# A change to a kernel

A Trainium2 kernel in raw Bass. Each change is traced through the code before it is run; then its result is given, and at the end why.

## The inputs

From the reference program:

~~~python
D_MODEL = 1024
BATCH = 1
SEQ = 1024
DEPTH = 1
DEC_BATCH = 8
DEC_SEQ = 4
PAST_LEN = 2048
PAGE_SIZE = 128
D_MIX = D_MODEL
D_A = D_MIX // 2
N_BLK_A = 8
BLK_W_A = D_A // N_BLK_A
CONV_W = 4
RG_C = 8.0
D_B = D_MIX - D_A
HEAD_DIM = 64
N_HEADS_B = D_B // HEAD_DIM
DILATED_CFG = ((128, 1), (512, 4), (2048, 16))
WIN_MAX = max(w for w, _ in DILATED_CFG)
Q_BLK = 128
ROPE_THETA = 10000.0
N_GROUPS = 4
N_EXP_PER_GROUP = 4
N_EXPERTS = N_GROUPS * N_EXP_PER_GROUP
TOP_K_INNER = 2
D_EXPERT = 512
DN_ALPHA = (2.0 * DEPTH) ** 0.25
DN_BETA = (8.0 * DEPTH) ** -0.25
LN_EPS = 1e-5
NEG_INF = -1e30
kernel_name = "hymba_rglru_dilated_hmoe_step"
F32 = jnp.float32
~~~

The reference program's inputs, by name, type and shape:

~~~text
x_prompt: float32 [1, 1024, 1024]
x_sample: float32 [8, 4, 1024]
state_conv: float32 [8, 3, 512]
state_rglru: float32 [8, 512]
cache_win_k: float32 [8, 2048, 8, 64]
cache_win_v: float32 [8, 2048, 8, 64]
c_prompt: float32 [1, 1024]
c_sample: float32 [8, 1024]
w_ada: float32 [1024, 6144]
b_ada: float32 [6144]
w_in: float32 [1024, 2560]
conv_w: float32 [4, 512]
conv_b: float32 [512]
w_rg_a: float32 [8, 64, 64]
b_rg_a: float32 [8, 64]
w_rg_x: float32 [8, 64, 64]
b_rg_x: float32 [8, 64]
rg_lambda: float32 [512]
g_norm_a: float32 [512]
g_norm_b: float32 [512]
w_out: float32 [1024, 1024]
ln1_g: float32 [1024]
ln1_b: float32 [1024]
w_router_group: float32 [1024, 4]
b_router_group: float32 [4]
w_router_expert: float32 [4, 1024, 4]
b_router_expert: float32 [4, 4]
w_exp_gate: float32 [16, 1024, 512]
w_exp_up: float32 [16, 1024, 512]
w_exp_down: float32 [16, 512, 1024]
ln2_g: float32 [1024]
ln2_b: float32 [1024]
~~~

## The kernel

This version passes the check below. Parts that the changes do not touch are left out, as marked.

~~~python
import math
from contextlib import ExitStack
import numpy as np
import concourse.bass as bass
from concourse import mybir
F32 = mybir.dt.float32
F32R = mybir.dt.float32r
I32 = mybir.dt.int32
ALU = mybir.AluOpType
ACT = mybir.ActivationFunctionType
X = mybir.AxisListType.X
P = 128
D = 1024
KD = D // P
SEQ = 1024
NT = SEQ // P
B = 8
TS = 4
NS = B * TS
TOK = SEQ + NS
DA = 512
CT = DA // P
DB = 512
# ... lines 24 to 26 left out
PAST = 2048
NMOD = 6
NSEQ = 1 + B
MW = 512
QUAD = 4
# ... lines 32 to 44 left out
NEAR = 512
FARM = (PAST - NEAR) // 16
SKEYS = NEAR + TS * FARM + NS
def aligned(offset):
    return (offset + 31) // 32 * 32
def ds(a, n):
    return bass.ds(a, n)
class Sem:
    def __init__(self, sem, unit=1, credit=0):
        self.sem, self.unit, self.credit = sem, unit, credit
    def at(self, events):
        value = (events + self.credit) * self.unit
        assert not isinstance(value, int) or value > 0, "no wait is needed here"
        return value
# ... lines 59 to 71 left out
        self.outer, self.per = self.base + self.n, per
# ... lines 73 to 77 left out
def block_semaphores(nc, ctx):
    taken = []
    def new(name):
        taken.append(nc.alloc_semaphore(name))
# ... lines 82 to 87 left out
def program(nc, a, out, dram):
    ctx = ExitStack()
    with ctx:
        def alloc(c):
            return lambda name, shape, dt=F32: c.enter_context(nc.sbuf_tensor(name, shape, dt))
        sb = alloc(ctx)
# ... lines 94 to 102 stand in the diff
            sbl = alloc(late)
            at_a = aligned(nc.sbuf_base)
            gelu_in = sbl("gelu_in", [P, CT, TOK])
            ssq = sbl("ssq", [P, NT + 1, CT])
            with ExitStack() as c2:
                sb2 = alloc(c2)
                at_q = aligned(nc.sbuf_base)
                qT = sb2("qT", [P, PAIRS, TOK])
                kT = sb2("kT", [P, PAIRS, TOK])
                at_v = aligned(nc.sbuf_base)
                v = sb2("v", [P, NT + 1, DB])
                front(nc, a, out, dram, ident, cols, silu, gelu_in, ssq, qT, kT, v, at_q, at_v, s_cache)
                at_b = aligned(nc.sbuf_base)
# ... lines 116 to 121 stand in the diff
                         for n, at in (("yah", at_q), ("ybh", at_q + 4 * CT * TOK), ("yal", at_a), ("ybl", at_b))}
                sampling(nc, a, ident, qT, kT, v, gelu_in, ybT, ssq, at_v, split, ring0, s_ring0, s_wo)
                mixing(nc, a, out, dram, ident, cols, gelu_in, ybT, ssq, logits, at_v, split, ring0, s_wo, s_rows)
        with ExitStack() as c4:
            sb4 = alloc(c4)
            route = {
                "w": sb4("w12", [P, 2, NT + 1]),
                "slot": sb4("slot_i", [P, 2, NT + 1], I32),
                "expert": sb4("expert_i", [1, SLOT_TILES], I32),
                "end": sb4("end_i", [1, NE], I32),
# ... lines 132 to 137 stand in the diff
                ew = {
                    "gate": sb5("e_wg", [P, KD, FE]),
                    "up": sb5("e_wu", [P, KD, FE]),
                    "down": sb5("e_wd", [P, KF, D]),
                    "s_gate": Sem(new_sem("e_wgate"), 16),
# ... lines 143 to 150 stand in the diff
    RING, RAW = 6, 2
    PIECE = 4 * P * KD
    NSR = B * (CONVW - 1) + B
    NTAIL = B * TS + (CONVW - 1) + 1 + B
# ... lines 155 to 158 left out
    HALF = MW // 2
# ... lines 160 to 166 left out
    with ExitStack() as ctx:
        new_sem = block_semaphores(nc, ctx)
        sb = lambda n, s, dt=F32: ctx.enter_context(nc.sbuf_tensor(n, s, dt))
        ps = lambda n, s: ctx.enter_context(nc.psum_tensor(n, s, F32))
        place = lambda n, s, offset: nc.alloc_sbuf_tensor_at(n, s, F32, offset=offset)
        S = lambda n, unit=1: Sem(new_sem(n), unit)
# ... lines 173 to 202 left out
        rows = place("rows", [40, P], at_wl + 5 * PIECE + 3072)
        mod = place("mod", [P, 2, HALF], at_wl + 3 * PIECE)
        slot = lambda i: at_q + 4 * TOK * i
# ... lines 206 to 215 left out
        s_x = [S(f"n_x{i}", 16) for i in range(4)]
        s_ak = [[S(f"n_a{h}{k}", 16) for k in range(KD)] for h in range(2)]
        s_rows = S("n_rows", 16)
# ... lines 219 to 234 left out
        s_mm = S("n_mm")
# ... lines 236 to 377 left out
        def _(pe):
# ... lines 379 to 387 left out
            def modulate(h, k):
                pe.wait_ge(s_ak[h][k].sem, s_ak[h][k].at(1))
                if h == 1 and k == 0:
                    pe.wait_ge(s_mod.sem, s_mod.at(1))
                for j in range(QUAD):
                    last = nc.tensor.matmul(psQ[QROWS * j:QROWS * (j + 1), 0:HALF], cT[:, k, :], wada[h][k][:, j * HALF:(j + 1) * HALF],
                                            start=(k == 0), stop=(k == KD - 1))
                last.then_inc(s_mm.sem, s_mm.unit)
# ... lines 396 to 706 left out
        def _(v):
# ... lines 708 to 819 left out
            v.wait_ge(s_bias.sem, s_bias.at(QUAD))
            v.wait_ge(s_xe.sem, s_xe.at(NTT))
            v.wait_ge(s_xv.sem, s_xv.at(NTT))
            for h in range(2):
                v.wait_ge(s_mm.sem, s_mm.at(KD * (h + 1)))
                nc.vector.tensor_tensor(mod[:, h, :], psQ[:, 0:HALF], bias[:, h, :], ALU.add).then_inc(s_mod.sem, s_mod.unit)
# ... lines 826 to 879 left out
def attention(nc, a, out, dram, ident, silu, qT, kT, v_all, ybT, ring0, s_ring0):
    FIRST = 2 * D // MW
    GROUPS = (NMOD * D // MW - FIRST) // QUAD
    RING = 4
    STEPS = PAIRS * NT
    PIECES = GROUPS * KD
    assert STEPS == 2 * PIECES
    HALF = 4
    with ExitStack() as ctx:
        new_sem = block_semaphores(nc, ctx)
        sb = lambda n, s, dt=F32: ctx.enter_context(nc.sbuf_tensor(n, s, dt))
        ps = lambda n, s: ctx.enter_context(nc.psum_tensor(n, s, F32))
        S = lambda n, unit=1: Sem(new_sem(n), unit)
# ... lines 893 to 899 left out
        rden = sb("rden", [P, 2, 2])
        psS = ps("a_psS", [P, 2, 2, 512])
# ... lines 902 to 908 stand in the diff
        s_in = S("a_in", 16)
        s_cp = S("a_cp", 16)
        s_cT = S("a_cT")
        s_mw = [S(f"a_mw{p}", 16) for p in range(RING)]
        s_mb = S("a_mb", 16)
        s_mz = S("a_mz")
        s_mm = S("a_mm")
# ... lines 916 to 930 left out
        rows = [divmod(s, NT) for s in range(STEPS)]
        chunks = [(t + HALF) // HALF for _, t in rows]
# ... lines 933 to 935 left out
        cv = a["cache_win_v"].rearrange("b s h d -> b s (h d)")
        ok, ov = (out[n].rearrange("b s h d -> b s (h d)") for n in ("k_s", "v_s"))
        def width(t, c):
            return min(HALF, t + 1 - HALF * c)
        @block.sync
        def _(sp):
# ... lines 942 to 947 stand in the diff
                if n >= RING:
                    sp.wait_ge(s_mm.sem, s_mm.at(n - RING + 1))
                at = (FIRST + QUAD * g) * MW
                sp.dma_start(wring[:, n % RING, :], w_ada[:, k, at:at + QUAD * MW]).then_inc(s_mw[n % RING].sem, s_mw[n % RING].unit)
                if n < GROUPS:
# ... lines 953 to 964 stand in the diff
        @block.gpsimd
        def _(pool):
# ... lines 967 to 971 left out
        def _(pe):
            def scores(s):
                p, t = rows[s]
# ... lines 975 to 995 left out
            def turn_divisor(s):
                pe.wait_ge(s_rb.sem, s_rb.at(s + 1))
                nc.tensor.transpose(psY[:, 1, :], rB[:, s % 2, :, :].rearrange("p h d -> p (h d)"), ident[:, :]).then_inc(s_rt.sem, s_rt.unit)
# ... lines 999 to 1009 left out
            def modulate(n):
                g, k = divmod(n, KD)
                pe.wait_ge(s_mw[n % RING].sem, s_mw[n % RING].at(n // RING + 1))
                if k == 0 and g > 0:
                    pe.wait_ge(s_me.sem, s_me.at(g))
                for j in range(QUAD):
                    last = nc.tensor.matmul(psM[QROWS * j:QROWS * (j + 1), :], cT[:, k, :], wring[:, n % RING, j * MW:(j + 1) * MW],
                                            start=(k == 0), stop=(k == KD - 1))
                last.then_inc(s_mm.sem, s_mm.unit)
            scores(0)
            scores(1)
            pe.wait_ge(s_cT.sem, s_cT.at(2))
# ... lines 1022 to 1029 stand in the diff
                    turn_divisor(s - 1)
                if chunks[s] == 2:
# ... lines 1032 to 1035 left out
        def _(v):
            def mask(s, c):
                p, t = rows[s]
# ... lines 1039 to 1064 left out
            def spread(s):
# ... lines 1066 to 1068 left out
                nc.vector.tensor_copy(rB[:, s % 2, :, :], rden[:, s % 2, :].unsqueeze(2).to_broadcast([P, 2, HD])).then_inc(s_rb.sem, s_rb.unit)
# ... lines 1070 to 1077 left out
            for s in range(STEPS):
# ... lines 1079 to 1084 left out
                    write(s - 1)
                if s + 2 < STEPS and chunks[s + 2] == 2:
# ... lines 1087 to 1094 stand in the diff
            write(STEPS - 1)
        @block.scalar
        def _(act):
            def exponential(s, hh):
                t = rows[s][1]
# ... lines 1100 to 1108 left out
            def copy_even(s, c):
# ... lines 1110 to 1114 left out
                nc.scalar.copy(pT[:, s % 2, 0, HALF * c:HALF * c + m, :], psT[:, 0, 0:m, :]).then_inc(s_tc[0].sem, s_tc[0].unit)
            def divisor(s):
# ... lines 1117 to 1119 left out
                nc.scalar.copy(rD[:, s % 2, :], psY[:, 1, :]).then_inc(s_rc.sem, s_rc.unit)
# ... lines 1121 to 1133 left out
            for g in range(GROUPS):
                act.wait_ge(s_me.sem, s_me.at(g + 1))
                for j in range(QUAD):
                    at = (FIRST + QUAD * g + j) * MW
                    act.dma_start(dram["mod"][:, at:at + MW], mod[QROWS * j:QROWS * j + NSEQ, g, :]).then_inc(s_mo.sem, s_mo.unit)
            act.wait_ge(s_mo.sem, s_mo.at(GROUPS * QUAD))
def sampling(nc, a, ident, qT, kT, v_all, ya, ybT, ssq, at_v, split, ring0, s_ring0, s_wo):
    G = B // 4
    KT_ = 8
    RING = 10
    PIECES = 8 * 2 * G
    NPC = 4 * 2 * G
    NW = 4
    with ExitStack() as ctx:
        new_sem = block_semaphores(nc, ctx)
        sb = lambda n, s, dt=F32: ctx.enter_context(nc.sbuf_tensor(n, s, dt))
# ... lines 1150 to 1156 stand in the diff
        kTs = sb("s_kTs", [P, 2, 4, PAIRS, P])
        qz = sb("s_qz", [P, B, PAIRS, NS])
        kown = sb("s_kown", [P, PAIRS, NS])
        bias = sb("s_bias", [P, SKEYS])
        lg = sb("s_lg", [P, SKEYS])
        pT = sb("s_pT", [P, KT_ + 1, P])
        own = sb("s_own", [P, DB])
        om = sb("s_om", [P, DB])
# ... lines 1165 to 1173 left out
        psS = ps("s_psS", [P, 2, 512])
        psP = ps("s_psP", [P, 4, P])
# ... lines 1176 to 1182 stand in the diff
        s_tp = S("s_tp")
        s_ka = S("s_ka")
# ... lines 1185 to 1187 left out
        s_lg = S("s_slg")
# ... lines 1189 to 1193 left out
        s_r = S("s_r")
# ... lines 1195 to 1212 left out
        near = [P] * 4 + [FARM] * 4
        at = [0, P, 2 * P, 3 * P] + [NEAR + FARM * i for i in range(4)]
# ... lines 1215 to 1221 stand in the diff
            kind, rest = divmod(n, NPC)
            g, h, c = rest // 8, rest // 4 % 2, rest % 4
# ... lines 1224 to 1226 left out
        def rows_of(n):
            kind, rest = divmod(n, NPC)
            return a[("cache_win_k", "cache_win_v")[kind]][4 * (rest // 8) + rest % 4].rearrange("s h d -> s (h d)")
        @block.sync
        def _(sp):
            sp.dma_start(bias[:, :], a["k_sbias"][:, 0, :]).then_inc(s_b.sem, s_b.unit)
            def load(n):
                if n >= RING:
                    s, value = consumed(n - RING)
                    sp.wait_ge(s.sem, s.at(value))
                if n // 4 % 2 == 0:
# ... lines 1238 to 1244 stand in the diff
                if n == 18:
                    sp.wait_ge(s_lg.sem, s_lg.at(1))
# ... lines 1247 to 1263 left out
        def _(pe):
            def turn(u, h):
# ... lines 1266 to 1270 left out
                for cc in range(2):
                    piece = k_piece(g, i // 4, 2 * h + cc)
                    if i % 4 == 0:
                        pe.wait_ge(s_ring[piece % RING].sem, s_ring[piece % RING].at(piece // RING + 1))
# ... lines 1275 to 1277 left out
            def scores(u):
# ... lines 1279 to 1283 left out
                if i == 0 and g >= 1:
                    pe.wait_ge(s_lg.sem, s_lg.at(g))
# ... lines 1286 to 1313 left out
            def values(g, part):
                if part == 0:
                    pe.wait_ge(s_pc.sem, s_pc.at(3 * g + 3))
                    if g >= 1:
                        pe.wait_ge(s_lg.sem, s_lg.at(2))
                for i in range(4) if part == 0 else range(4, KT_ + 1):
                    for c in range(4):
                        if i < KT_:
                            piece = v_piece(g, i // 4, c)
                            if i % 4 == 0:
                                pe.wait_ge(s_ring[piece % RING].sem, s_ring[piece % RING].at(piece // RING + 1))
# ... lines 1325 to 1333 left out
            def select(g):
                pe.wait_ge(s_om.sem, s_om.at(g + 1))
                pe.wait_ge(s_in.sem, s_in.at(2))
                pe.wait_ge(s_lg.sem, s_lg.at(G))
# ... lines 1338 to 1382 left out
        def _(act):
# ... lines 1384 to 1413 left out
            nc.scalar.copy(weights[1][0:FARM, 4:8, :], turn_to[1][1][0:FARM, :, :]).then_inc(s_pc.sem, s_pc.unit)
# ... lines 1415 to 1417 left out
        def _(v):
# ... lines 1419 to 1425 left out
            def mask(g):
# ... lines 1427 to 1430 left out
                nc.vector.tensor_tensor_reduce(
                    out=lg[:, :], in0=psS[:, :, :].rearrange("p a n -> p (a n)")[:, 0:SKEYS], in1=bias[:, :],
                    scale=-0.125, scalar=3e38, op0=ALU.add, op1=ALU.min, accum_out=mn[:, g:g + 1]).then_inc(s_lg.sem, s_lg.unit)
# ... lines 1434 to 1455 left out
            def diagonal(x):
# ... lines 1457 to 1459 left out
                nc.vector.tensor_tensor(dg[:, :, :], ident[:, :].unsqueeze(1).to_broadcast([P, NT, P]),
                                        rab[:, x, :].unsqueeze(2).to_broadcast([P, NT, P]), ALU.mult).then_inc(s_dg.sem, s_dg.unit)
# ... lines 1462 to 1472 left out
            def weigh(g):
                nc.vector.reciprocal(rden[:, g:g + 1], den[:, g:g + 1]).then_inc(s_r.sem, s_r.unit)
                v.wait_ge(s_r.sem, s_r.at(g + 1))
# ... lines 1476 to 1531 left out
def mixing(nc, a, out, dram, ident, cols, ya, ybT, ssq, logits, at_v, split, ring0, s_wo, s_rows):
# ... lines 1533 to 1535 left out
    with ExitStack() as ctx:
        new_sem = block_semaphores(nc, ctx)
        sb = lambda n, s, dt=F32: ctx.enter_context(nc.sbuf_tensor(n, s, dt))
        ps = lambda n, s: ctx.enter_context(nc.psum_tensor(n, s, F32))
        place = lambda n, s, offset, dt=F32: nc.alloc_sbuf_tensor_at(n, s, dt, offset=offset)
        S = lambda n, unit=1: Sem(new_sem(n), unit)
# ... lines 1542 to 1549 stand in the diff
        woh = sb("x_woh", [P, KD, D], F32R)
        u2 = place("x_u2", [P, 2, D], at_v)
        u2T = place("x_u2T", [P, KD, P], at_v + 8 * D)
        zz = place("x_zz", [P, D], at_v + 12 * D)
        lt = place("x_lt", [P, P], at_v + 16 * D)
# ... lines 1555 to 1567 stand in the diff
        dq = place("x_dq", [NS, 2, NS], at_v + 16 * D + 1536)
        half = sb("x_half", [NS, 2])
# ... lines 1570 to 1578 left out
        s_gt = S("x_gt", 16)
        s_cq = S("x_cq", 16)
        s_x = [S(f"x_xt{p}", 16) for p in range(2)]
# ... lines 1582 to 1595 left out
        s_mm = S("x_mm")
# ... lines 1597 to 1614 left out
        s_r = S("x_r")
# ... lines 1616 to 1618 left out
        modrow = dram["mod"]
# ... lines 1620 to 1627 left out
        def _(sp):
# ... lines 1629 to 1631 left out
            def load(t):
                if t >= 2:
                    sp.wait_ge(s_z.sem, s_z.at(t - 1))
                sp.dma_start(xt[0:rows_of(t), t % 2, :], xp[t * P:(t + 1) * P, :] if t < NT else xsm).then_inc(s_x[t % 2].sem, s_x[t % 2].unit)
            def store(t):
                n = rows_of(t)
                sp.wait_ge(s_u2.sem, s_u2.at(t + 1))
                sp.dma_start(dram["u2"][t * P:t * P + n, :], u2[0:n, t % 2, :]).then_inc(s_o2[t % 2].sem, s_o2[t % 2].unit)
# ... lines 1640 to 1643 left out
                sp.dma_start(dram["x1"][t * P:t * P + n, :], x1[0:n, t % 2, :]).then_inc(s_o1[t % 2].sem, s_o1[t % 2].unit)
# ... lines 1645 to 1648 left out
            sp.dma_start(lnb[:, :], a["ln1_b"].rearrange("(o n) -> o n", o=1).to_broadcast([P, D])).then_inc(s_g[1].sem, s_g[1].unit)
            sp.dma_start(mods["sh2"][:, :], prompt_mod("sh2")).then_inc(s_g[2].sem, s_g[2].unit)
            sp.dma_start(lng[:, :], a["ln1_g"].rearrange("(o n) -> o n", o=1).to_broadcast([P, D])).then_inc(s_g[3].sem, s_g[3].unit)
            sp.dma_start(mods["gt1"][:, :], prompt_mod("gt1")).then_inc(s_gt.sem, s_gt.unit)
# ... lines 1653 to 1658 left out
            sp.dma_start(br[:, 0:NG], a["b_router_group"].rearrange("(o n) -> o n", o=1).to_broadcast([P, NG])).then_inc(s_c.sem, s_c.unit)
            sp.dma_start(br[:, NG:], a["b_router_expert"].rearrange("(o g) e -> o (g e)", o=1).to_broadcast([P, NE])).then_inc(s_c.sem, s_c.unit)
            for k, j in names.items():
                for b in range(B):
                    sp.dma_start(modq[k][TS * b:TS * (b + 1), :], modrow[1 + b:2 + b, j * D:(j + 1) * D].to_broadcast([TS, D])).then_inc(s_cq.sem, s_cq.unit)
# ... lines 1664 to 1668 left out
        def _(pool):
            nc.gpsimd.memset(half[:, :], -0.5).then_inc(s_z0.sem, s_z0.unit)
            nc.gpsimd.memset(logits[:, NT, :], 0.0).then_inc(s_z0.sem, s_z0.unit)
# ... lines 1672 to 1679 left out
            for t in range(NT):
# ... lines 1681 to 1684 left out
                nc.gpsimd.tensor_tensor(x1[0:n, par, :], z[0:n, par, :], lng[0:n, :], ALU.mult).then_inc(s_gain.sem, s_gain.unit)
                pool.wait_ge(s_gain.sem, s_gain.at(t + 1))
                nc.gpsimd.tensor_tensor(x1[0:n, par, :], x1[0:n, par, :], lnb[0:n, :], ALU.add).then_inc(s_x1.sem, s_x1.unit)
        @block.vector
        def _(v):
# ... lines 1690 to 1748 left out
            def offset(t):
# ... lines 1750 to 1754 left out
            def modulate(t):
                n, par = rows_of(t), t % 2
                m = mods if t < NT else modq
                v.wait_ge(s_n.sem, s_n.at(t + 1))
                if t >= 2:
                    v.wait_ge(s_o2[par].sem, s_o2[par].at(t // 2))
                    v.wait_ge(s_ut.sem, s_ut.at(t - 1))
                st.link(nc.vector.tensor_tensor(u2[0:n, par, :], z[0:n, par, :], m["sc2"][0:n, :], ALU.mult))
                nc.vector.tensor_tensor(u2[0:n, par, :], u2[0:n, par, :], m["sh2"][0:n, :], ALU.add).then_inc(s_u2.sem, s_u2.unit)
            def route(t):
# ... lines 1765 to 1925 left out
def routing(nc, a, ident, logits, route, ew, new_sem, sb, at_early, psW, psC, psI):
    NTT = NT + 1
    S = lambda n, unit=1, credit=0: Sem(new_sem(n), unit, credit)
    spot = [at_early]
    def early(name, shape, dt=F32):
        at, spot[0] = spot[0], aligned(spot[0] + 4 * math.prod(shape[1:]))
        return nc.alloc_sbuf_tensor_at(name, shape, dt, offset=at)
    table = sb("table", [P, ROUTE])
    at, taken = {}, 0
    for name, wide_ in ROUTE_PARTS:
        at[name] = table[:, taken:taken + wide_]
        taken += wide_
    at_tiles = sum(n for _, n in ROUTE_PARTS[:5])
    ranks, valid, before, iota = at["ranks"], at["valid"], at["before"], at["iota"]
# ... lines 1940 to 1965 left out
    slot = early("slot_f", [P, 2, NTT])
# ... lines 1967 to 1989 left out
    def load(sp):
        sp.dma_start(table[:, :], a["k_route"]).then_inc(s_in.sem, s_in.unit)
        for name in ("gate", "up"):
            sp.dma_start(ew[name][:, :, :], a[f"w_exp_{name}"][0, :, :].rearrange("(k p) f -> p k f", p=P)).then_inc(ew[f"s_{name}"].sem, 16)
    def tokens(pool):
        pool.wait_ge(s_slot.sem, s_slot.at(1))
        for k in range(2):
# ... lines 1997 to 1999 left out
            nc.gpsimd.tensor_tensor(token_at[:, k, :, :], in_tile[:, k, :, :],
                                    tokid.unsqueeze(2).to_broadcast([P, NTT, SLOT_TILES]), ALU.mult).then_inc(s_tok.sem, s_tok.unit)
# ... lines 2002 to 2006 left out
    def sums(pe):
# ... lines 2008 to 2011 left out
        for k in range(2):
            pe.wait_ge(s_row.sem, s_row.at(k + 1))
            pe.wait_ge(s_tok.sem, s_tok.at(k + 1))
            for t in range(NTT):
                rows = P if t < NT else NS
# ... lines 2017 to 2019 left out
    def slots(v):
# ... lines 2021 to 2060 left out
        nc.vector.tensor_tensor(both[:, :, :], both[:, :, :], valid.unsqueeze(2).to_broadcast([P, NTT, NE]), ALU.mult).then_inc(s_m.sem, s_m.unit)
# ... lines 2062 to 2087 left out
        for k in range(2):
            nc.vector.tensor_tensor(row_hot[:, k, :, :], iota.unsqueeze(1).to_broadcast([P, NTT, P]),
                                    row_of[:, k, :].unsqueeze(2).to_broadcast([P, NTT, P]), ALU.is_equal).then_inc(s_row.sem, s_row.unit)
        st.after(nc.vector.tensor_copy(route["slot"][:, :, :], slot[:, :, :]))
# ... lines 2092 to 2095 left out
        st.link(nc.vector.tensor_copy(route["expert"][:, :], ekr[0:1, :]))
        st.link(nc.vector.tensor_copy(route["end"][:, :], end[0:1, :]))
# ... lines 2098 to 2100 left out
        st.link(nc.vector.tensor_copy(route["pairs"][:, :], npair[:, :]))
        v.sem_inc(s_ready.sem, s_ready.unit)
# ... lines 2103 to 2109 stand in the diff
        ps = lambda n, s: ctx.enter_context(nc.psum_tensor(n, s, F32))
        S = lambda n, unit=1, credit=0: Sem(new_sem(n), unit, credit)
        s_pass = new_sem("e_pass")
        s_gu_w, s_d_w = {n: ew[f"s_{n}"] for n in ("gate", "up")}, ew["s_d"]
        H_, L_ = 0, 1
        w = {n: [sb(f"e_{n}{p}", [P, KD, FE], F32R) for p in "hl"] for n in ("gate", "up")}
        at_down = aligned(nc.sbuf_base)
# ... lines 2117 to 2131 left out
        s_x = [S(f"e_x{p}", 16) for p in range(2)]
# ... lines 2133 to 2154 left out
        load_routes, place_tokens, exponentials, sums, slots, s_ready, s_list = routing(
            nc, a, ident, logits, route, ew, new_sem, sb, at_down, tile_expert(psY[:, 0, :]), tile_expert(psY[:, 1, :]), psH[:, 0, 0:SLOT_TILES])
# ... lines 2157 to 2173 left out
        def _(sp):
            def load_gate_up(e):
                for name, split in (("gate", GUC // 2), ("up", GUC)):
                    sp.wait_ge(s_wl.sem, s_wl.at(GUC * (e - 1) + split))
                    sp.dma_start(ew[name][:, :, :], a[f"w_exp_{name}"][ds(e, 1), :, :].rearrange("o (k p) f -> p (o k) f", p=P)).then_inc(s_gu_w[name].sem, s_gu_w[name].unit)
            def load_down(e):
                if not isinstance(e, int) or e >= 1:
# ... lines 2181 to 2189 stand in the diff
            load_down(NE - 1)
            sp.wait_ge(s_ready.sem, s_ready.at(1))
            n = sp.value_load(route["pairs"][0:1, 0:1], min_val=FULL, max_val=PAIRED)
            sp.wait_ge(s_zero.sem, s_zero.at(1))
            with sp.Fori(FULL + 1, PAIRED + 1) as i:
                with sp.If(i > n):
                    for par in range(2):
                        for half in range(2):
                            sp.dma_start(dram["y"][ds((2 * i + par) * P, P), half * 512:(half + 1) * 512], zero[:, :]).then_inc(s_un.sem, s_un.unit)
# ... lines 2199 to 2202 left out
        def _(act):
            def split(e, t, name):
# ... lines 2205 to 2208 left out
                for k in range(0, KD, 2):
                    nc.scalar.copy(w[name][H_][:, k:k + 2, :], ew[name][:, k:k + 2, :]).then_inc(s_wh.sem, s_wh.unit)
            def split_down(e, t):
# ... lines 2212 to 2214 left out
                for k in range(KF):
                    nc.scalar.copy(w["down"][H_][:, k, :], ew["down"][:, k, :]).then_inc(s_dh.sem, s_dh.unit)
            def x_half(t, par, half):
                act.wait_ge(s_t.sem, s_t.at(2 * t + half + 1))
                act.wait_ge(s_up.sem, s_up.at(t - 1))
                nc.scalar.copy(xT[H_][:, par, 4 * half:4 * half + 4, :], psT[:, :, :]).then_inc(s_xh.sem, s_xh.unit)
# ... lines 2221 to 2224 left out
            def hidden(t, par):
                act.wait_ge(s_ht.sem, s_ht.at(t + 1))
                act.wait_ge(s_dn.sem, s_dn.at(2 * (t - 1)))
                nc.scalar.copy(hT[H_][:, par, :, :], psH[:, :, :]).then_inc(s_hh.sem, s_hh.unit)
            def y_half(t, half):
                act.wait_ge(s_dn.sem, s_dn.at(2 * t + half + 1))
                act.wait_ge(s_o[half].sem, s_o[half].at(t))
                nc.scalar.copy(y[:, half, :], psY[:, half, :]).then_inc(s_y.sem, s_y.unit)
                act.wait_ge(s_y.sem, s_y.at(2 * t + half + 1))
                act.dma_start(dram["y"][ds(t * P, P), half * 512:(half + 1) * 512], y[:, half, :]).then_inc(s_o[half].sem, s_o[half].unit)
            def pair(t0):
                for par in range(2):
# ... lines 2237 to 2242 left out
                    x_half(t + 2, par, 0)
                    when_new(act, t + 2, split, "gate")
                    x_half(t + 2, par, 1)
                    when_new(act, t + 2, split, "up")
                    when_new(act, t + 1, split_down)
            exponentials(act)
            split(0, 0, "gate")
# ... lines 2250 to 2261 stand in the diff
            hidden(t, 0)
            gate_tanh(t + 1, 1)
# ... lines 2264 to 2275 left out
        def _(pool):
# ... lines 2277 to 2283 left out
            def fetch(t, par):
                pool.wait_ge(s_t.sem, s_t.at(2 * (t - 1)))
                nc.gpsimd.tensor_copy(ids[:, par:par + 1], route["ids"][:, ds(t, 1)]).then_inc(s_id.sem, s_id.unit)
                pool.wait_ge(s_id.sem, s_id.at(t + 1))
                pool.sem_inc(s_pass, 1)
                nc.gpsimd.indirect_dma_start(
                    out=xg[:, par, :], out_offset=None, in_=dram["u2"],
                    in_offset=bass.IndirectOffsetOnAxis(ap=ids[:, par:par + 1], axis=0)).then_inc(s_x[par].sem, s_x[par].unit)
# ... lines 2292 to 2294 left out
            for rows in s_rows["x1"], s_rows["u2"]:
                pool.wait_ge(rows[0].sem, rows[0].at(NT // 2 + 1))
                pool.wait_ge(rows[1].sem, rows[1].at(NT // 2))
# ... lines 2298 to 2304 left out
        def _(v):
            def rest(e, t, name):
                first = GUC // 2 if name == "up" else 0
                for i in range(GUC // 2):
                    v.wait_ge(s_wh.sem, s_wh.at(GUC * e + first + i + 1))
                    nc.vector.tensor_tensor(w[name][L_][:, 2 * i:2 * i + 2, :], ew[name][:, 2 * i:2 * i + 2, :], w[name][H_][:, 2 * i:2 * i + 2, :],
                                            ALU.subtract).then_inc(s_wl.sem, s_wl.unit)
            def rest_down(e, t):
                for k in range(KF):
                    v.wait_ge(s_dh.sem, s_dh.at(KF * e + k + 1))
                    nc.vector.tensor_tensor(w["down"][L_][:, k, :], ew["down"][:, k, :], w["down"][H_][:, k, :], ALU.subtract).then_inc(s_dl.sem, s_dl.unit)
            def x_half(t, par, half):
                v.wait_ge(s_xh.sem, s_xh.at(2 * t + half + 1))
                blocks = slice(4 * half, 4 * half + 4)
                nc.vector.tensor_tensor(xT[L_][:, par, blocks, :], psT[:, :, :], xT[H_][:, par, blocks, :], ALU.subtract).then_inc(s_tc.sem, s_tc.unit)
# ... lines 2320 to 2332 left out
            def pair(t0):
                for par in range(2):
# ... lines 2335 to 2338 left out
                    x_half(t + 2, par, 0)
                    when_new(v, t + 2, rest, "gate")
                    x_half(t + 2, par, 1)
                    when_new(v, t + 2, rest, "up")
# ... lines 2343 to 2357 stand in the diff
            gated(t + 1, 1)
            hidden(t + 1, 1)
# ... lines 2360 to 2362 left out
        def _(pe):
            def turn(t, par, half):
                pe.wait_ge(s_x[par].sem, s_x[par].at(t // 2 + 1))
# ... lines 2366 to 2387 left out
            def up(t, par):
                e = pe.value_load(route["expert"][0:1, ds(t, 1)], min_val=0, max_val=NE - 1)
                pe.wait_ge(s_h.sem, s_h.at(t - 1))
                gate_or_up(e, t, par, 1, "up").then_inc(s_up.sem, s_up.unit)
# ... lines 2392 to 2407 left out
            def pair(t0):
                for par in range(2):
# ... lines 2410 to 2412 left out
                    up(t + 1, 1 - par)
# ... lines 2414 to 2417 left out
            sums(pe)
            pe.wait_ge(s_ready.sem, s_ready.at(1))
# ... lines 2420 to 2428 stand in the diff
            up(t + 1, 1)
            down(t, 0, 0)
            down(t, 0, 1)
# ... lines 2432 to 2438 stand in the diff
    with ExitStack() as ctx:
        new_sem = block_semaphores(nc, ctx)
# ... lines 2441 to 2450 stand in the diff
        z = sb("f_z", [P, LAG, D])
        zz = sb("f_zz", [P, D])
# ... lines 2453 to 2462 stand in the diff
        s_e = S("f_e")
        s_dg = S("f_dg")
# ... lines 2465 to 2476 left out
        modrow = dram["mod"]
# ... lines 2478 to 2480 left out
        one = lambda i, t: col[0:rows_of(t), i, t:t + 1]
        @block.sync
# ... lines 2483 to 2497 stand in the diff
            sp.wait_ge(s_out.sem, s_out.at(NTT))
            if cached:
                sp.wait_ge(s_cache.sem, s_cache.at(cached))
        @block.gpsimd
        def _(pool):
            for t in range(NTT):
                n = rows_of(t)
                for k in range(2):
# ... lines 2506 to 2512 stand in the diff
                nc.gpsimd.tensor_tensor(x1[0:n, t, :], x1[0:n, t, :], lnb[0:n, :], ALU.add).then_inc(s_o.sem, s_o.unit)
        @block.tensor
# ... lines 2515 to 2526 left out
        def _(v):
            st = Steps(v, s_ch)
            st.link(nc.vector.memset(eps[:, :], EPS))
            v.sem_inc(s_e.sem, s_e.unit)
# ... lines 2531 to 2537 stand in the diff
                v.wait_ge(s_py.sem, s_py.at(t + 1))
                if t == NT:
# ... lines 2540 to 2542 left out
                nc.vector.tensor_tensor(zt, psY[0:n, t % 4, :, :].rearrange("p a n -> p (a n)"), (gt if t < NT else gq)[0:n, :], ALU.mult).then_inc(s_zy.sem, s_zy.unit)
                v.wait_ge(s_zy.sem, s_zy.at(t + 1))
                v.wait_ge(s_x[t].sem, s_x[t].at(1))
                nc.vector.scalar_tensor_tensor(out=zt, in0=x1[0:n, t, :], scalar=ALPHA, in1=zt, op0=ALU.mult, op1=ALU.add,
# ... lines 2547 to 2554 left out
                nc.vector.tensor_tensor(one(NB, t), one(RS, t), one(NM, t), ALU.mult).then_inc(s_nb.sem, s_nb.unit)
# ... lines 2556 to 2562 stand in the diff
                if t >= 1:
                    scales(t - 1)
# ... lines 2565 to 2570 left out
        def _(act):
            for b in range(B):
                act.dma_start(gq[TS * b:TS * (b + 1), :], modrow[1 + b:2 + b, J * D:(J + 1) * D].to_broadcast([TS, D])).then_inc(s_gq.sem, s_gq.unit)
# ... lines 2574 to 2589 left out
def constants():
# ... lines 2591 to 2610 left out
    far = np.concatenate([16 * np.arange(FARM) + i for i in range(TS)])
    cached = np.concatenate([near, far])
# ... lines 2613 to 2644 left out
_SCRATCH = [("mod", (1 + B, NMOD * D)), ("x1", (TOK, D)), ("u2", (TOK, D)),
            ("y", (SLOT_TILES * P, D)), ("k_new", (NS, DB)), ("v_new", (NS, DB))]
def kernel(**inputs):
# ... lines 2648 to 2654 left out
    dram = {n: nc.dram_tensor(f"scratch_{n}", s, F32, kind="Internal").ap() for n, s in _SCRATCH}
# ... lines 2656 to 2658 left out
~~~

## The check

Each version is built for the chip and then run in the instruction-level simulator with its race detector on. The run must end, and the outputs must be finite and agree with the reference within bounds. A version can fail by a data race, a semaphore race, a deadlock, NaN or inf, wrong values, a read of memory that it has not written, or a refusal by the build. The simulator fills memory that was never written with NaN and refuses most reads of bytes that still belong to an earlier tile.

## Change 1, to the kernel above

~~~diff
--- before.py
+++ after.py
@@ -94,9 +94,10 @@
         ident = sb("ident", [P, P])
         cols = sb("cols", [P, 40])
         silu = sb("silu", [P, KD, NSEQ])
-        s_ring0 = [Sem(nc.alloc_semaphore(f"ring{j}"), 16) for j in range(4)]
+        s_ring0 = [Sem(nc.alloc_semaphore(f"ring{j}"), 16) for j in range(8)]
         s_wo = [Sem(nc.alloc_semaphore(f"wo{j}"), 16) for j in range(4)]
         s_rows = {n: [Sem(nc.alloc_semaphore(f"{n}_rows{p}"), 16) for p in range(2)] for n in ("x1", "u2")}
+        s_tables = Sem(nc.alloc_semaphore("tables"), 16)
         s_cache = Sem(nc.alloc_semaphore("cache"), 16)
         logits = sb("logits", [P, NT + 1, NG + NE])
         with ExitStack() as late:
@@ -116,6 +117,7 @@
                 ybT = sb2("ybT", [P, PAIRS, TOK])
                 at_r = aligned(nc.sbuf_base)
                 ring0 = {"at": at_r, "slots": sb2("ring0", [P, 4, 4, DB]),
+                         "at_far": aligned(nc.sbuf_base), "far": sb2("ring_far", [P, 4, 4, DB]),
                          "wo": nc.alloc_sbuf_tensor_at("wo_early", [P, 4, D], F32, offset=at_r + 2 * 16 * DB)}
                 attention(nc, a, out, dram, ident, silu, qT, kT, v, ybT, ring0, s_ring0)
                 split = {n: nc.alloc_sbuf_tensor_at(n, [P, CT, TOK], F32R, offset=at)
@@ -132,6 +134,7 @@
                 "pairs": sb4("pairs_i", [1, 1], I32),
                 "ids": sb4("ids", [P, SLOT_TILES], I32),
             }
+            tables = [sb4(n, [P, D]) for n in ("f_gt", "f_lng", "f_lnb")]
             with ExitStack() as c5:
                 sb5 = alloc(c5)
                 new_sem = block_semaphores(nc, c5)
@@ -143,8 +146,8 @@
                     "s_up": Sem(new_sem("e_wup"), 16),
                     "s_d": Sem(new_sem("e_wdn"), 16),
                 }
-                experts(nc, a, out, dram, ident, logits, route, ew, s_rows)
-            finish(nc, a, out, dram, ident, route, s_cache, 12)
+                experts(nc, a, out, dram, ident, logits, route, ew, s_rows, tables, s_tables)
+            finish(nc, a, out, dram, ident, route, tables, s_tables, s_cache, 12)
 def front(nc, a, out, dram, ident, cols, silu, ga, ssq, qT, kT, v_all, at_q, at_v, s_cache):
     CV, CB, BA, BX, LM = 0, 16, 20, 24, 28
     CH = TOK // 3
@@ -902,7 +905,8 @@
         psT = ps("a_psT", [P, 2, HALF, P])
         psY = ps("a_psY", [P, 2, P])
         psM = ps("a_psM", [P, MW])
-        wring = sb("a_wring", [P, RING, QUAD * MW])
+        assert RING * QUAD * MW <= 16 * DB
+        wring = nc.alloc_sbuf_tensor_at("a_wring", [P, RING, QUAD * MW], F32, offset=ring0["at_far"])
         mbias = sb("a_mbias", [P, GROUPS, MW])
         mod = sb("a_mod", [P, GROUPS, MW])
         cT = sb("a_cT", [P, KD, QROWS])
@@ -942,6 +946,8 @@
             sp.dma_start(bias[:, :], a["k_bias"]).then_inc(s_in.sem, s_in.unit)
             w_ada = a["w_ada"].rearrange("(k p) n -> p k n", p=P)
             b_ada = a["b_ada"].rearrange("(o n) -> o n", o=1)
+            def copy(b):
+                sp.dma_start(ov[b:b + 1, 0:PAST - TS, :], cv[b:b + 1, TS:PAST, :]).then_inc(s_cp.sem, s_cp.unit)
             sp.wait_ge(s_mz.sem, s_mz.at(1))
             for n in range(PIECES):
                 g, k = divmod(n, KD)
@@ -953,12 +959,17 @@
                     for j in range(QUAD):
                         at = (FIRST + QUAD * n + j) * MW
                         sp.dma_start(mbias[QROWS * j:QROWS * j + NSEQ, n, :], b_ada[:, at:at + MW].to_broadcast([NSEQ, MW])).then_inc(s_mb.sem, s_mb.unit)
-                if n % 4 == 3:
-                    b = CT + n // 4
-                    sp.dma_start(ov[b:b + 1, 0:PAST - TS, :], cv[b:b + 1, TS:PAST, :]).then_inc(s_cp.sem, s_cp.unit)
             for c in range(4):
                 rows = a["cache_win_k"][c].rearrange("s h d -> s (h d)")[PAST - NEAR:PAST, :]
                 sp.dma_start(ring0["slots"][:, c, :, :], rows.rearrange("(p i) n -> p i n", i=4)).then_inc(s_ring0[c].sem, s_ring0[c].unit)
+            copy(CT)
+            copy(CT + 1)
+            sp.wait_ge(s_mm.sem, s_mm.at(PIECES))
+            for c in range(4):
+                rows = a["cache_win_k"][c].rearrange("s h d -> s (h d)")[0:PAST - NEAR, :]
+                sp.dma_start(ring0["far"][0:FARM, c, :, :], rows.rearrange("(m i) n -> m i n", i=16)[:, 0:4, :]).then_inc(s_ring0[4 + c].sem, s_ring0[4 + c].unit)
+            copy(CT + 2)
+            copy(CT + 3)
             for dst, new in ((ok, "k_new"), (ov, "v_new")):
                 sp.dma_start(dst[:, PAST - TS:PAST, :], dram[new].rearrange("(b t) n -> b t n", t=TS)).then_inc(s_cp.sem, s_cp.unit)
             sp.wait_ge(s_cp.sem, s_cp.at(B - CT + 2))
@@ -1022,8 +1033,8 @@
             for s in range(STEPS):
                 if s + 2 < STEPS:
                     scores(s + 2)
-                if s % 2 == 1:
-                    modulate(s // 2)
+                if 1 <= s <= PIECES:
+                    modulate(s - 1)
                 turn(s, 0)
                 if s > 0:
                     values(s - 1)
@@ -1087,8 +1098,8 @@
                     mask(s + 2, 1)
                 if chunks[s] == 2:
                     copy_odd(s, 1)
-                if s % 16 == 15:
-                    g = s // 16
+                if s in (KD, PIECES):
+                    g = s // KD - 1
                     v.wait_ge(s_mb.sem, s_mb.at(GROUPS * QUAD))
                     v.wait_ge(s_mm.sem, s_mm.at(KD * (g + 1)))
                     nc.vector.tensor_tensor(mod[:, g, :], psM[:, :], mbias[:, g, :], ALU.add).then_inc(s_me.sem, s_me.unit)
@@ -1150,7 +1161,7 @@
         ps = lambda n, s: ctx.enter_context(nc.psum_tensor(n, s, F32))
         place = lambda n, s, offset, dt=F32: nc.alloc_sbuf_tensor_at(n, s, dt, offset=offset)
         S = lambda n, unit=1: Sem(new_sem(n), unit)
-        ring1 = sb("s_ring", [P, RING - 4, 4, DB])
+        ring1 = sb("s_ring", [P, RING - 8, 4, DB])
         wo = ring0["wo"]
         yah, ybh, yal, ybl = (split[n] for n in ("yah", "ybh", "yal", "ybl"))
         sq = place("s_sqb", [P, CT, SEQ], at_v)
@@ -1176,7 +1187,7 @@
         psO = ps("s_psO", [P, DB])
         s_in = S("s_in", 16)
         s_b = S("s_b", 16)
-        s_ring = [*s_ring0, *(S(f"s_r{j}", 16) for j in range(4, RING))]
+        s_ring = [*s_ring0, *(S(f"s_r{j}", 16) for j in range(8, RING))]
         s_z = S("s_z")
         s_q = S("s_q")
         s_own = S("s_ownc")
@@ -1215,7 +1226,8 @@
         keys = near + [NS]
         start = at + [SKEYS - NS]
         ROUNDS = ((0, 1, 2, 3), (4, 5, 6, 7), (8,))
-        slot = lambda n: ring0["slots"][:, n % RING, :, :] if n % RING < 4 else ring1[:, n % RING - 4, :, :]
+        early = (ring0["slots"], ring0["far"], ring1)
+        slot = lambda n: early[n % RING // 4][:, n % RING % 4, :, :]
         k_piece = lambda g, h, c: 8 * g + 4 * h + c
         v_piece = lambda g, h, c: NPC + 8 * g + 4 * h + c
         def consumed(n):
@@ -1238,7 +1250,7 @@
                     sp.dma_start(slot(n), rows_of(n)[PAST - NEAR:PAST, :].rearrange("(p i) n -> p i n", i=4)).then_inc(s_ring[n % RING].sem, s_ring[n % RING].unit)
                 else:
                     sp.dma_start(slot(n)[0:FARM], rows_of(n)[0:PAST - NEAR, :].rearrange("(m i) n -> m i n", i=16)[:, 0:4, :]).then_inc(s_ring[n % RING].sem, s_ring[n % RING].unit)
-            for n in range(4, PIECES):
+            for n in range(8, PIECES):
                 if n == 8:
                     sp.dma_start(own[:, :], a["k_own"]).then_inc(s_in.sem, s_in.unit)
                     sp.dma_start(sel[:, :, :], a["k_sel"]).then_inc(s_in.sem, s_in.unit)
@@ -1542,8 +1554,8 @@
         at_w = ring0["at"] + 2 * 16 * DB
         xt = place("x_xt", [P, 2, D], ring0["at"])
         z = place("x_z", [P, 2, D], ring0["at"] + 8 * D)
-        assert aligned(nc.sbuf_base) == at_w + 4 * 4 * D
-        rest = sb("x_wo_rest", [P, KD // 2, D])
+        assert ring0["at_far"] == at_w + 4 * 4 * D
+        rest = place("x_wo_rest", [P, KD // 2, D], ring0["at_far"])
         wo = lambda i: ring0["wo"][:, i, :] if i < KD // 2 else rest[:, i - KD // 2, :]
         wol = place("x_wol", [P, KD, D], at_w, F32R)
         yah, ybh, yal, ybl = (split[n] for n in ("yah", "ybh", "yal", "ybl"))
@@ -1555,13 +1567,13 @@
         names = {"gt1": 2, "sh2": 3, "sc2": 4}
         mods = {k: sb(f"x_{k}", [P, D]) for k in names}
         modq = {k: sb(f"xs_{k}", [NS, D]) for k in names}
-        lng = sb("x_lng", [P, D])
-        lnb = sb("x_lnb", [P, D])
+        lng = place("x_lng", [P, D], ring0["at_far"] + 16 * D)
+        lnb = place("x_lnb", [P, D], ring0["at_far"] + 20 * D)
         wr = sb("x_wr", [P, KD, 32])
         br = sb("x_br", [P, NL])
         sel = sb("x_sel", [P, NL])
         one = sb("x_one", [P, 1])
-        x1 = sb("x_x1", [P, 2, D])
+        x1 = place("x_x1", [P, 2, D], ring0["at_far"] + 24 * D)
         ones = place("x_ones", [NS, P], at_v + 16 * D + 512)
         sqs = place("x_sqs", [P, CT, NS], at_v + 16 * D + 1024)
         rq = sb("x_rq", [NS, 2])
@@ -2103,7 +2115,7 @@
         v.wait_ge(s_it.sem, s_it.at(1))
         nc.vector.tensor_copy(route["ids"][:, :], psI).then_inc(s_list.sem, s_list.unit)
     return load, tokens, exponentials, sums, slots, s_ready, s_list
-def experts(nc, a, out, dram, ident, logits, route, ew, s_rows):
+def experts(nc, a, out, dram, ident, logits, route, ew, s_rows, tables, s_tables):
     with ExitStack() as ctx:
         new_sem = block_semaphores(nc, ctx)
         sb = lambda n, s, dt=F32: ctx.enter_context(nc.sbuf_tensor(n, s, dt))
@@ -2181,9 +2193,16 @@
                     sp.wait_ge(s_dl.sem, s_dl.at(KF * e))
                 sp.dma_start(ew["down"][:, :, :], a["w_exp_down"][ds(e, 1), :, :].rearrange("o (k p) f -> p (o k) f", p=P)).then_inc(s_d_w.sem, s_d_w.unit)
             load_routes(sp)
-            sp.wait_ge(s_x[0].sem, s_x[0].at(1))
+            for rows in s_rows["x1"], s_rows["u2"]:
+                sp.wait_ge(rows[0].sem, rows[0].at(NT // 2 + 1))
+                sp.wait_ge(rows[1].sem, rows[1].at(NT // 2))
             load_down(0)
+            sp.wait_ge(s_x[1].sem, s_x[1].at(1))
             load_gate_up(1)
+            gt, lng, lnb = tables
+            sp.dma_start(gt[:, :], dram["mod"][0:1, (NMOD - 1) * D:NMOD * D].to_broadcast([P, D])).then_inc(s_tables.sem, s_tables.unit)
+            sp.dma_start(lng[:, :], a["ln2_g"].rearrange("(o n) -> o n", o=1).to_broadcast([P, D])).then_inc(s_tables.sem, s_tables.unit)
+            sp.dma_start(lnb[:, :], a["ln2_b"].rearrange("(o n) -> o n", o=1).to_broadcast([P, D])).then_inc(s_tables.sem, s_tables.unit)
             with sp.Fori(2, NE) as e:
                 load_gate_up(e)
                 load_down(e - 1)
@@ -2250,12 +2269,12 @@
             split(0, 0, "up")
             x_half(0, 0, 0)
             x_half(0, 0, 1)
+            x_half(1, 1, 0)
+            x_half(1, 1, 1)
             split_down(0, 0)
             act.wait_ge(s_ready.sem, s_ready.at(1))
             gate_tanh(0, 0)
             when_new(act, 1, split, "gate")
-            x_half(1, 1, 0)
-            x_half(1, 1, 1)
             when_new(act, 1, split, "up")
             pair(0)
             t = each_pair(act, pair, 1)
@@ -2343,15 +2362,15 @@
                     when_new(v, t + 1, rest_down)
             slots(v)
             rest(0, 0, "gate")
+            rest(0, 0, "up")
             x_half(0, 0, 0)
             x_half(0, 0, 1)
-            rest(0, 0, "up")
+            x_half(1, 1, 0)
+            x_half(1, 1, 1)
             rest_down(0, 0)
             gated(0, 0)
             when_new(v, 1, rest, "gate")
             hidden(0, 0)
-            x_half(1, 1, 0)
-            x_half(1, 1, 1)
             when_new(v, 1, rest, "up")
             t = each_pair(v, pair)
             hidden_rest(t, 0)
@@ -2420,9 +2439,9 @@
             turn(0, 0, 0)
             turn(0, 0, 1)
             gate(0, 0)
-            up(0, 0)
             turn(1, 1, 0)
             turn(1, 1, 1)
+            up(0, 0)
             t = each_pair(pe, pair)
             gate(t + 1, 1)
             turn_hidden(t)
@@ -2432,7 +2451,7 @@
             turn_hidden(t + 1)
             down(t + 1, 1, 0)
             down(t + 1, 1, 1)
-def finish(nc, a, out, dram, ident, route, s_cache=None, cached=0):
+def finish(nc, a, out, dram, ident, route, tables, s_tables, s_cache=None, cached=0):
     NTT = NT + 1
     J = 5
     LAG = 3
@@ -2441,10 +2460,8 @@
         sb = lambda n, s, dt=F32: ctx.enter_context(nc.sbuf_tensor(n, s, dt))
         ps = lambda n, s: ctx.enter_context(nc.psum_tensor(n, s, F32))
         S = lambda n, unit=1: Sem(new_sem(n), unit)
-        gt = sb("f_gt", [P, D])
+        gt, lng, lnb = tables
         gq = sb("f_gq", [NS, D])
-        lng = sb("f_lng", [P, D])
-        lnb = sb("f_lnb", [P, D])
         y = sb("f_y", [P, 2, NTT, D])
         x1 = sb("f_x1", [P, NTT, D])
         dg = sb("f_dg", [P, 2, NTT, P])
@@ -2453,10 +2470,7 @@
         eps = sb("f_eps", [P, 1])
         col = sb("f_col", [P, 5, NTT])
         psY = ps("f_psY", [P, 4, 2, 512])
-        s_gt = S("f_gt", 16)
         s_gq = S("f_gq", 16)
-        s_lg = S("f_lng", 16)
-        s_lb = S("f_lnb", 16)
         s_y = [S(f"f_y{t}", 16) for t in range(NTT)]
         s_x = [S(f"f_x{t}", 16) for t in range(NTT)]
         s_ch = new_sem("f_ch")
@@ -2483,15 +2497,11 @@
         def _(sp):
             yp = out["y_p"].rearrange("o s d -> (o s) d")
             ys = out["y_s"].rearrange("b t d -> (b t) d")
-            sp.dma_start(gt[:, :], modrow[0:1, J * D:(J + 1) * D].to_broadcast([P, D])).then_inc(s_gt.sem, s_gt.unit)
             for t in range(NTT):
                 n = rows_of(t)
                 if t >= 2:
                     sp.wait_ge(s_y[t - 2].sem, s_y[t - 2].at(2))
                 sp.dma_start(x1[0:n, t, :], dram["x1"][t * P:t * P + n, :]).then_inc(s_x[t].sem, s_x[t].unit)
-                if t == 0:
-                    sp.dma_start(lng[:, :], a["ln2_g"].rearrange("(o n) -> o n", o=1).to_broadcast([P, D])).then_inc(s_lg.sem, s_lg.unit)
-                    sp.dma_start(lnb[:, :], a["ln2_b"].rearrange("(o n) -> o n", o=1).to_broadcast([P, D])).then_inc(s_lb.sem, s_lb.unit)
             for t in range(NTT):
                 sp.wait_ge(s_o.sem, s_o.at(t + 1))
                 sp.dma_start(yp[t * P:(t + 1) * P, :] if t < NT else ys, x1[0:rows_of(t), t, :]).then_inc(s_out.sem, s_out.unit)
@@ -2506,7 +2516,7 @@
                     nc.gpsimd.indirect_dma_start(
                         out=y[0:n, k, t, :], out_offset=None, in_=dram["y"],
                         in_offset=bass.IndirectOffsetOnAxis(ap=route["slot"][0:n, k, t:t + 1], axis=0)).then_inc(s_y[t].sem, s_y[t].unit)
-            pool.wait_ge(s_lb.sem, s_lb.at(1))
+            pool.wait_ge(s_tables.sem, s_tables.at(3))
             for t in range(NTT):
                 n = rows_of(t)
                 pool.wait_ge(s_g.sem, s_g.at(t + 1))
@@ -2531,7 +2541,7 @@
             for k in range(2):
                 nc.vector.tensor_tensor(dg[:, k, :, :], ident[:, :].unsqueeze(1).to_broadcast([P, NTT, P]),
                                         route["w"][:, k, :].unsqueeze(2).to_broadcast([P, NTT, P]), ALU.mult).then_inc(s_dg.sem, s_dg.unit)
-            v.wait_ge(s_gt.sem, s_gt.at(1))
+            v.wait_ge(s_tables.sem, s_tables.at(3))
             def combine(t):
                 n = rows_of(t)
                 zt = z[0:n, t % LAG, :]
@@ -2556,7 +2566,6 @@
             def gain(t):
                 n = rows_of(t)
                 v.wait_ge(s_n.sem, s_n.at(t + 1))
-                v.wait_ge(s_lg.sem, s_lg.at(1))
                 nc.vector.tensor_tensor(x1[0:n, t, :], z[0:n, t % LAG, :], lng[0:n, :], ALU.mult).then_inc(s_g.sem, s_g.unit)
             for t in range(NTT):
                 combine(t)
~~~

### Trace

1. The hunks in order.
   - Program: `s_ring0` grows to 8, `s_tables` is new, and `ring0` gains `"far"` and `"at_far"`. Three [P, D] `tables` are allocated under `sb4`.
   - Attention: `a_wring` is placed at `at_far`. The cache copies move behind the piece loop, and four far key pieces are loaded after it. `modulate(s - 1)` runs for s = 1..16, and the evacuation is at s = 8 and 16.
   - Sampling: `ring1` falls to 2 slots, `slot` is a three-way choice, and loads start at n = 8.
   - Mixing: `rest`, `lng`, `lnb` and `x1` are placed inside the far region.
   - Experts: sync waits for `s_rows` before `load_down(0)` and for `s_x[1]` before `load_gate_up(1)`, then issues three table loads. Early halves are reordered on ACT, Vector and PE.
   - Finish: the tables come in as arguments, and `s_tables` replaces `s_gt`, `s_lg` and `s_lb`.

2. Space in attention, sampling and mixing. `ring_far` is 4·4·512·4 = 32768 bytes. `a_wring` is 4·2048·4 = 32768, so attention has the same total and the assert holds (8192 <= 8192). `ring1` goes from 49152 to 16384, so sampling is equal. Mixing drops `rest` 16384, `lng` and `lnb` 8192 and `x1` 8192, together 32768. All three totals are unchanged.

3. Places inside the far region in mixing. `rest` takes 0..16D, `lng` 16D..20D, `lnb` 20D..24D, `x1` 24D..32D, which is 32768 bytes exactly. `wol` starts at `at_w` = `at_r` + 16384 and is 32768 long. It ends at `at_far` + 16384, where `lng` begins. The assert on `at_far` holds: `at_r` + 32768 equals `at_w` + 16384. No overlap there.

4. Does a far key load overwrite weights that PE still reads? Sync runs `sp.wait_ge(s_mm.sem, s_mm.at(PIECES))`, value 16, before the first write to `ring0["far"]`. The increment sits on the last matmul of `modulate(15)`, and the Trainium skill's tensor engine page says matmuls complete in program order. All weight slots have been read by then. Closed.

5. Can the denser modulation deadlock? Piece n = 4 waits `s_mm.at(1)`, from `modulate(0)` at s = 1. At s = 8 PE does `scores(10)`, `modulate(7)` and the rest of iteration 8; Vector at the end of iteration 8 waits `s_mm.at(8)` and raises `s_me` to 1. PE at s = 9 issues `modulate(8)`, which waits `s_me.at(1)`. Vector's work up to that point needs only PE iterations through 8: `mask(10, ..)` needs `scores(10)`, and row 8 has one chunk. The bias wait of 8 loads is met because n = 0 and 1 issue them without a ring wait. At s = 16 g = 16//8 - 1 = 1 and `s_mm` reaches 16 through `modulate(15)`, issued by PE in that same iteration. No cycle. `psM` is overwritten in group 1 only after `s_me`, so no bank collision arises.

6. The cache copy count: `copy(CT)` to `copy(CT + 3)` give 4, the two new-row stores give 2, and the wait is `B - CT + 2` = 6. It matches, and only the complete total is awaited.

7. Do the prefetched pieces match the ring? Pieces 4..7 have g = 0, h = 1, c = 0..3. `rows_of(n)` gives batch n % 4, so far rows of batches 0..3, as attention loads with `s_ring0[4 + c]`. `slot(4)` selects `early[1]` index 0, `slot(8)` gives `ring1` 0, `slot(10)` gives `slots` 0, `slot(31)` gives `slots` 1. `s_ring` has 8 + 2 = 10 entries, and the PE wait `piece // RING + 1` is 1 for pieces 4..7. The far load writes partitions 0..95; the load at n = 4..7 in the earlier code wrote the same 96 from the same rows. `wo` still lies over ring slots 2 and 3. Consistent.

8. Experts addresses, taking the base as zero. `at_a` is near 1.7 KB, `at_v` near 52.5 KB, `at_far` near 120.6 KB. So `u2` in mixing is near 52.5..60.7 KB and the new `x1` near 145.2..153.4 KB. With tables, `e_wg` begins near 14.5 KB, `e_wd` spans about 47.3..63.7 KB, and `at_down` is about 129.2 KB. `e_wd` now overlaps `u2`, whose last stores may be in flight. Sync waits `rows[0].at(5)` and `rows[1].at(4)` for both outputs first: tiles 0, 2, 4, 6, 8 and 1, 3, 5, 7. That load is ordered.

9. Routing scratch starts at `at_down` and could reach the new `x1` after about 16 KB. `row_hot` is 9216 bytes; `token_at` and `in_tile` add a few KB; most other scratch declarations and the end of mixing's sync program are left out. Whether Vector writes there before the final `x1` stores are read cannot be decided from the printed lines. It remains a possible fault.

10. Is the experts space enough? Weights end near 162 KB; `xT`, `hT`, `y`, `zero` and the gather buffer would reach roughly 201 KB against about 212,800 bytes. The other buffers are left out, so the total cannot be formed. Moderate risk only.

11. Start order in experts. ACT: split gate, split up, `x_half(0)` twice, `x_half(1)` twice, `split_down`. Vector: both rests, `x_half(0)` twice, `x_half(1)` twice, `rest_down`. PE: `turn(0)`, `gate(0)`, `turn(1)`, `up(0)`. Vector's up rest needs ACT's up split, which precedes ACT's `x_half`. ACT's `x_half(1)` waits `s_up.at(0)`; since `s_up.at(-1)` for tile 0 must be positive, the credit is at least 2, and value 0 + credit needs no `up`. Hence `turn(1)` before `up(0)` makes no cycle. Event numbers keep their per-semaphore order.

12. Sync's wait on `s_x[1].at(1)`: tile 1's fetch waits `s_t.at(0)`, which is credit. A later fetch on that semaphore (tile 3) waits `s_t.at(4)`, and turn 1, which itself waits `s_x[1].at(1)`, comes before that. So no second gather fills the count. `load_gate_up(1)` still waits `s_wl`.

13. ACT's `split_down(0, 0)` overwrites the scratch at `at_down`, but it follows `x_half`, which needs `s_t` and so the gather, the listing and the routing before it. The move of `load_down(0)` does not touch that.

14. Tables: three DMAs raise `s_tables` by 48, and both Pool and Vector wait `at(3)` before any use. Vector's single wait precedes every `gain`, so the dropped `s_lg` wait is covered. `dram["mod"]` column 5·1024 was stored in attention, which ends with a wait on `s_mo.at(GROUPS * QUAD)`. `sb4` outlives `c5`, so the experts buffers and those of finish lie above the tables.

15. Forecast: no certain fault was met. The riskiest new access is the far key load over `a_wring`, closed by `sp.wait_ge(s_mm.sem, s_mm.at(PIECES))`. What remains is the overlap of early routing scratch with the moved `x1`, a race, and the experts space total. Neither is shown by printed lines, so a pass is the likelier result.

Verdict before the run: it passes the check (chance of passing: 70 in 100).

### Result

The version passed the check. It also gave the right result on a Trainium2 chip.

## Why change 1 passed

A near version failed with a data race:

~~~text
RaceCondition: Single-core race (core 0)
WRITE(e_wd) without proper synchronization with prior op READ(x_u2_6267) that updates u2_rows0 to 80, but this WRITE only waited on u2_rows0 >= 64. Both are SDMA packets (numbered per (queue, engine) ring, over the whole run, in the order their producers registered them): prior is packets on HWDGE queue of SP (qSPDynamicHW) engines 0,1,2,3,4,5,6,7,8,9,10,11,12,13,14,15 (#226 on engine 0); current is packets on HWDGE queue of SP (qSPDynamicHW) engines 0,1,2,3,4,5,6,7,8,9,10,11,12,13,14,15 (#231 on engine 0): the two DMAs spray these bytes over their engines differently (or the simulator does no [cut]
[cut]
~~~

From that version to this one:

~~~diff
--- before.py
+++ after.py
@@ -2194,4 +2194,7 @@
                 sp.dma_start(ew["down"][:, :, :], a["w_exp_down"][ds(e, 1), :, :].rearrange("o (k p) f -> p (o k) f", p=P)).then_inc(s_d_w.sem, s_d_w.unit)
             load_routes(sp)
+            for rows in s_rows["x1"], s_rows["u2"]:
+                sp.wait_ge(rows[0].sem, rows[0].at(NT // 2 + 1))
+                sp.wait_ge(rows[1].sem, rows[1].at(NT // 2))
             load_down(0)
             sp.wait_ge(s_x[1].sem, s_x[1].at(1))
~~~

The place most easily broken is `load_down(0)`. Three tables of 4096 bytes each now lie below the expert weights, so `e_wd` moves up 12288 bytes, from about 35 to 51 KB to about 47 to 64 KB (a recount from the printed shapes; the route sizes are partly left out). It now covers `u2` at `at_v`, about 52.5 to 60.7 KB. The last `dram["u2"]` stores may still be reading those bytes.

The change also drops `s_x[0].at(1)`, a wait that earlier stood behind Pool's waits on `s_rows`. What closes it is the loop over `s_rows["x1"], s_rows["u2"]` with `rows[0].at(NT // 2 + 1)` and `rows[1].at(NT // 2)`, five and four stores.

The near version differs only by that loop. Its message names the write to `e_wd`, the prior read of `x_u2`, 80 required and 64 known. 80 is 5 × 16, the store of tile 8. The 64 likely comes through `modulate`, where tile 8 waits `s_o2[par].at(t // 2)`, four events.

The message gives the reason: these two DMAs are on one queue but spray the bytes over their engines differently, so they are not ordered; the Trainium skill's DMA page likewise says that one queue does not order two DMAs and tells the author to wait for the full completion count.

The trace in hindsight. The forecast was right. Step 8 decided it: it placed `e_wd` over `u2` and named the waits that order the load. Step 15 ranked the far key load as riskiest, while the near version's run shows that the `e_wd` load is the access that fails without its line. 

Steps 9 and 10 left doubts, on routing scratch over the moved `x1` and on experts space; the pass settles both for the simulator and the build, and the chip gave the right result. Step 10's 201 KB, and step 13's place for the down weights at `at_down`, rest on left-out lines. The trace did not check what the tables themselves overlay at the old `gelu_in`.

To carry over. When a new long-lived buffer shifts later allocations, recompute which earlier tile each DMA-written buffer now covers, and make sure that the load is ordered behind the last store that reads that tile, for example by a wait for its full completion count; issuing both DMAs on the same queue does not order them when they spray the bytes over their engines differently.
